# A change to a kernel

A Trainium2 kernel in raw Bass. Each change is traced through the code before it is run; then its result is given, and at the end why.

## The inputs

From the reference program:

~~~python
D_MODEL = 1024
BATCH = 1
SEQ = 512
DEPTH = 2
HEAD_DIM = 64
FOX_HEADS = 6
DIFF_HEADS = 4
DIFF_QK_DIM = 32
DIFF_V_DIM = 64
DSA_HEADS = 6
DSA_KV_DIM = 64
IDX_HEADS = 4
IDX_DIM = 64
DSA_TOPK = 256
ROPE_THETA = 500000.0
ROPE_FRACTION = 4
Q_BLOCK = 128
NORM_EPS = 1e-6
FFN_HIDDEN = -(-8 * D_MODEL // (3 * 256)) * 256
MIX_WIDTH = FOX_HEADS * HEAD_DIM + DIFF_HEADS * DIFF_V_DIM + DSA_HEADS * HEAD_DIM
SPLIT_SIZES = (
    FOX_HEADS * HEAD_DIM,
    FOX_HEADS * HEAD_DIM,
    FOX_HEADS * HEAD_DIM,
    FOX_HEADS,
    DIFF_HEADS * 2 * DIFF_QK_DIM,
    DIFF_HEADS * 2 * DIFF_QK_DIM,
    DIFF_HEADS * DIFF_V_DIM,
    DSA_HEADS * HEAD_DIM,
    DSA_KV_DIM,
    DSA_KV_DIM,
    IDX_HEADS * IDX_DIM,
    IDX_DIM,
    IDX_HEADS,
)
IN_WIDTH = sum(SPLIT_SIZES)
DEPTH_2 = 1
CHUNK = 64
LEFT_CHUNKS = 8
BAND = LEFT_CHUNKS + 1
ATTN_HEADS = 8
D_ATTN = ATTN_HEADS * HEAD_DIM
MAX_REL = 256
REL_FUTURE = CHUNK - 1
N_REL = REL_FUTURE + MAX_REL + 1
N_BRANCH = 2
def setup_inputs(seed=0):
    out = dict(first_inputs(seed))
    for name, value in second_inputs(seed + 1).items():
        if name != "x":
            out[name + "_2"] = value
    return out
def setup_inputs(seed=0):
    import zlib
    import numpy as np
    out = dict(_drawn_inputs(seed))
    spreads = {}
    factors = {'fox_qn': 5.565,
     'fox_kn': 5.888,
     'diff_qn': 3.655,
     'diff_kn': 3.068,
     'diff_subln': 3.412,
     'dsa_qn': 8.0,
     'dsa_kn': 5.714,
     'mix_norm_gain_2': 3.372,
     'b_gate_2': 5.967,
     'q_gain_2': 8.0,
     'k_gain_2': 8.0,
     'rel_bias_2': 3.531,
     'ssm_lambda_re_2': 64.0,
     'ssm_lambda_im_2': 3.157,
     'ssm_b_re_2': 3.153,
     'ssm_b_im_2': 3.804,
     'ssm_c_re_2': 3.437,
     'ssm_c_im_2': 3.564,
     'b_glu_2': 26.963,
     'group_bias_2': 35.522,
     'expert_bias_2': 36.451,
     'ffn_norm_gain_2': 5.537}
    for name, (base, spread) in spreads.items():
        noise = np.random.default_rng([zlib.crc32(name.encode()), seed]).standard_normal(out[name].shape)
        drawn = base * np.exp(spread * noise) if base else spread * noise
        out[name] = __import__('jax').numpy.asarray(drawn.astype(out[name].dtype))
    for name, factor in factors.items():
        out[name] = (out[name] * factor).astype(out[name].dtype)
    return out
~~~

## The kernel

This version passes the check below. Parts that the changes do not touch are left out, as marked.

~~~python
import math
from contextlib import ExitStack
import concourse.bass as bass
from concourse import mybir
F32 = mybir.dt.float32
F32R = mybir.dt.float32r
ALU = mybir.AluOpType
ACT = mybir.ActivationFunctionType
AX = mybir.AxisListType.X
P = 128
SEQ = 512
TB = SEQ // P
D = 1024
KD = D // P
DEPTH = 2
# ... lines 16 to 19 left out
HEAD = 64
# ... lines 21 to 30 left out
HB = HID // P
# ... lines 32 to 38 left out
GROUPS, GROUP, STATE = 32, 16, 64
ST = GROUPS * STATE // P
# ... lines 41 to 43 left out
EXPERTS = MOE_G * MOE_E
ROUTES = MOE_G + EXPERTS
CHOSEN = 2
SPILLS = (CHOSEN * SEQ - EXPERTS) // P
# ... lines 48 to 61 left out
PAR = {name: sum(n for _, n in PARAMS[:i]) for i, (name, _) in enumerate(PARAMS)}
PAR_COLS = sum(n for _, n in PARAMS)
class Core:
# ... lines 65 to 83 stand in the diff
        count[0] += 1
        ins.then_inc(sem, 1)
        engine.wait_ge(sem, count[0])
    return link
def inverse_root(nc, link, v, root, t):
    link(nc.vector.reciprocal(root, root))
    link(nc.vector.tensor_tensor(t, root, root, ALU.mult))
    link(nc.vector.tensor_tensor(t, t, v, ALU.mult))
    link(nc.vector.tensor_scalar(t, t, -0.5, 1.5, ALU.mult, ALU.add))
    link(nc.vector.tensor_tensor(root, root, t, ALU.mult))
def pairs(engine, n, step, peel_last=False):
# ... lines 95 to 97 left out
    if turns > 0:
        with engine.Fori(0, turns) as turn:
            step(2 * turn + 2, 0, False)
# ... lines 101 to 107 stand in the diff
        gain_row = None
        if rows is not None:
            xs, gain_row, gain_row_dram = rows
        else:
            xs = core.sb(f"{name}_normed", [P, TB, D], ctx=st) if norm else src
# ... lines 113 to 115 left out
        banks = [core.psum(f"{name}_ps{b}", [P, SEQ], st) for b in range(4)]
# ... lines 117 to 125 left out
        with nc.Block() as block:
            @block.sync
            def _(sp):
                if gain is not None:
                    sp.dma_start(gain[:], gain_dram).then_inc(gain_in, 16)
                if gain_row is not None:
                    sp.dma_start(gain_row[:], gain_row_dram).then_inc(gain_in, 16)
                if ahead:
                    ahead(sp)
            if norm:
                @block.gpsimd
                def _(pool):
                    nc.gpsimd.memset(half[:], -0.5).then_inc(rooted, 1)
                    for t in range(TB):
                        pool.wait_ge(squared_dve if t % 2 else squared, t // 2 + 1)
                        s_t = ss[:, t:t + 1]
                        nc.gpsimd.tensor_scalar(s_t, s_t, 1.0 / D, NORM_EPS, ALU.mult, ALU.add).then_inc(rooted, 1)
                        pool.wait_ge(rooted, 2 * t + 2)
                        nc.gpsimd.tensor_tensor(rstd[:, t:t + 1], s_t, half[:, t:t + 1], ALU.pow).then_inc(rooted, 1)
            @block.scalar
            def _(act):
                if norm:
                    for t in range(0, TB, 2):
                        nc.scalar.activation(scratch[t][:], src[:, t, :], ACT.Square,
                                             accum_out=ss[:, t:t + 1]).then_inc(squared, 1)
                if gain is not None:
                    act.wait_ge(gain_in, 16)
                for k in range(tiles):
                    act.wait_ge(turned, k + 1)
                    if gain is None:
                        nc.scalar.copy(hi[:, k, :], banks[k % 4][:]).then_inc(hi_done, 1)
# ... lines 157 to 164 stand in the diff
                    for t in range(1, TB, 2):
                        nc.vector.tensor_tensor_reduce(out=scratch[t][:], in0=src[:, t, :], in1=src[:, t, :], scale=1.0,
                                                       scalar=0.0, op0=ALU.mult, op1=ALU.add,
                                                       accum_out=ss[:, t:t + 1]).then_inc(squared_dve, 1)
                    for t in range(TB):
                        dve.wait_ge(rooted, 2 * t + 3)
                        if gain_row is not None:
                            if t == 0:
                                dve.wait_ge(gain_in, 16)
                            nc.vector.scalar_tensor_tensor(xs[:, t, :], src[:, t, :], rstd[:, t:t + 1], gain_row[:],
                                                           ALU.mult, ALU.mult).then_inc(scaled, 1)
                        else:
                            nc.vector.tensor_scalar(xs[:, t, :], src[:, t, :], rstd[:, t:t + 1], None,
                                                    ALU.mult).then_inc(scaled, 1)
                if gain is not None:
                    dve.wait_ge(gain_in, 16)
                for k in range(tiles):
                    dve.wait_ge(hi_done, k + 1)
                    hi_k = hi[:, k, :].bitcast(F32)
                    if gain is None:
                        nc.vector.tensor_tensor(lo[:, k, :], banks[k % 4][:], hi_k, ALU.subtract).then_inc(lo_done, 1)
# ... lines 186 to 193 stand in the diff
                    last = nc.tensor.transpose(banks[k % 4][:, t * P:(t + 1) * P], xs[:, t, k * P:(k + 1) * P], ident)
                    if t == TB - 1:
                        last.then_inc(turned, 1)
                early = 4 if norm else 0
                for t in range(TB if norm else 0):
                    pe.wait_ge(scaled, t + 1)
                    for k in range(early):
                        turn(k, t)
                for k in range(early, tiles):
                    if k >= 4:
                        pe.wait_ge(lo_done, k - 3)
                    for t in range(TB):
                        turn(k, t)
class FirstChunks:
    def __init__(self, core, name, chunk_dram, ctx):
        self.core, self.dram = core, chunk_dram
        self.loaded = [core.sem(f"{name}_chunk_in{c}", ctx) for c in range(2)]
        self.hi_done = core.sem(f"{name}_chunk_hi", ctx)
        self.lo_done = core.sem(f"{name}_chunk_lo", ctx)
    def load(self, sp, c):
        sp.dma_start(self.core.raw[c][:], self.dram(c)).then_inc(self.loaded[c], 16)
    def split_hi(self, act):
        act.wait_ge(self.loaded[0], 16)
        self.core.nc.scalar.copy(self.core.w_hi[0][:], self.core.raw[0][:]).then_inc(self.hi_done, 1)
    def split_lo(self, dve):
        dve.wait_ge(self.hi_done, 1)
        self.core.nc.vector.tensor_tensor(self.core.w_lo[0][:], self.core.raw[0][:], self.core.w_hi[0][:].bitcast(F32),
                                          ALU.subtract).then_inc(self.lo_done, 1)
class NextNorm:
    def __init__(self, core, name, slots, gain_row, banks, ctx):
        self.core, self.slots, self.gain_row, self.banks = core, slots, gain_row, banks
        self.gain_in, self.squared, self.rooted, self.scaled, self.turned, self.hi_done, self.lo_done = (
            core.sem(f"{name}_{n}", ctx) for n in ("gain_in", "squared", "rooted", "scaled", "turned", "hi_done", "lo_done"))
    def load_gain(self, sp, gain_dram):
        sp.dma_start(self.gain_row, gain_dram).then_inc(self.gain_in, 16)
# ... lines 229 to 232 left out
    def square(self, act, t):
        if t >= 2:
            act.wait_ge(self.turned, 2 * (t - 1))
        self.core.nc.scalar.activation(self.slots[t % 2], self.core.x[:, t, :], ACT.Square,
                                       accum_out=self.core.norm_ss[:, t:t + 1]).then_inc(self.squared, 1)
    def root(self, pool, t):
        s_t = self.core.norm_ss[:, t:t + 1]
        pool.wait_ge(self.squared, t + 1)
        self.core.nc.gpsimd.tensor_scalar(s_t, s_t, 1.0 / D, NORM_EPS, ALU.mult, ALU.add).then_inc(self.rooted, 1)
        pool.wait_ge(self.rooted, 2 * t + 1)
        self.core.nc.gpsimd.tensor_tensor(self.core.norm_rstd[:, t:t + 1], s_t, self.core.norm_half[:, t:t + 1],
                                          ALU.pow).then_inc(self.rooted, 1)
    def scale(self, dve, t):
        if t == 0:
            dve.wait_ge(self.gain_in, 16)
        dve.wait_ge(self.rooted, 2 * t + 2)
        self.core.nc.vector.scalar_tensor_tensor(self.slots[t % 2], self.core.x[:, t, :], self.core.norm_rstd[:, t:t + 1],
                                                 self.gain_row, ALU.mult, ALU.mult).then_inc(self.scaled, 1)
    def turn(self, pe, t):
        pe.wait_ge(self.scaled, t + 1)
        if t >= 2:
            pe.wait_ge(self.lo_done, 2 * (t - 1))
        for h in range(2):
            for k in range(4):
                col = (4 * h + k) * P
                last = self.core.nc.tensor.transpose(self.banks[2 * (t % 2) + h][:, k * P:(k + 1) * P],
                                                     self.slots[t % 2][:, col:col + P], self.core.const[:, C_ID:C_ID + P])
            last.then_inc(self.turned, 1)
    def hi(self, act, t):
        for h in range(2):
            bank, hi, _ = self.half(t, h)
            act.wait_ge(self.turned, 2 * t + h + 1)
            self.core.nc.scalar.copy(hi, bank).then_inc(self.hi_done, 1)
    def lo(self, dve, t):
        for h in range(2):
            bank, hi, lo = self.half(t, h)
            dve.wait_ge(self.hi_done, 2 * t + h + 1)
            self.core.nc.vector.tensor_tensor(lo, bank, hi.bitcast(F32), ALU.subtract).then_inc(self.lo_done, 1)
# ... lines 271 to 276 stand in the diff
        raw_gu = core.raw[1], core.raw[0]
        raw_d = core.sb(f"{name}_raw_d", [P, HB, D], ctx=st)
        gain_row = core.sb(f"{name}_gain_row", [P, D], ctx=st)
        d_hi = [core.sb(f"{name}_d_hi{s}", [P, HB, D], F32R, ctx=st) for s in range(2)]
        d_lo = [core.sb(f"{name}_d_lo{s}", [P, HB, D], F32R, ctx=st) for s in range(2)]
# ... lines 282 to 284 left out
        up_ps = [[core.psum(f"{name}_up{m}{b}", [P, SEQ], st) for b in range(HB)] for m in range(2)]
# ... lines 286 to 297 left out
        norm = NextNorm(core, f"{name}_norm", [raw_d[:, n, :] for n in range(2)], gain_row[:],
                        [up_ps[m][b] for b in range(HB) for m in range(2)], st)
        first = FirstChunks(core, f"{name}_next", next_chunk, st)
        with nc.Block() as block:
            @block.sync
            def _(sp):
# ... lines 304 to 314 left out
                norm.load_gain(sp, next_gain)
                pairs(sp, groups, step)
                sp.wait_ge(lo_done, 3 * (groups - 1) + 1)
                for c in range(2):
                    first.load(sp, c)
# ... lines 320 to 325 stand in the diff
                return ((raw_gu[0][:], gu_hi[s][0][:], gu_lo[s][0][:]), (raw_gu[1][:], gu_hi[s][1][:], gu_lo[s][1][:]),
                        (raw_d[:], d_hi[s][:], d_lo[s][:]))
# ... lines 328 to 471 left out
NORMED = (1, 2, 3, 4, 6, 7, 9, 10)
# ... lines 473 to 491 left out
    return (16, 17, 19)[p], 18, HEAD * m, HEAD * (m + 1)
def mixer(core, w, layer):
# ... lines 494 to 499 stand in the diff
    with ExitStack() as st:
# ... lines 501 to 504 left out
        o_flat = core.sb("mix_out", [P, TB * D], ctx=st)
# ... lines 506 to 509 left out
        root = [core.sb(f"mix_root{p}", [P, TB * 8], ctx=st) for p in range(len(NORMED))]
# ... lines 511 to 542 left out
        def sem(name):
            return core.sem(f"mix_{name}", st)
        par_in, w_loaded = sem("par_in"), [sem("w_in0"), sem("w_in1")]
        norm = NextNorm(core, "n2", [sqk[:].rearrange("p t d -> p (t d)")[:, n * D:(n + 1) * D] for n in range(2)],
                        fqk[:].rearrange("p t h d -> p (t h d)")[:, 0:D], [s_ps[0], s_ps[1], s_ps[2], t_ps[0]], st)
# ... lines 548 to 590 left out
        with nc.Block() as block:
            @block.sync
            def _(sp):
                sp.dma_start(par[:], w["params"][layer].partition_broadcast(P)).then_inc(par_in, 16)
                sp.dma_start(core.lam_init[:], w["lam"][layer].partition_broadcast(P)).then_inc(par_in, 16)
                sp.dma_start(core.gain_t[:], w["gain_t"][layer]).then_inc(par_in, 16)
                for c in range(2, MIX_CHUNKS):
                    if c >= 3:
                        sp.wait_ge(lo_done, split(c - 2, 1))
                    sp.dma_start(w_raw[c % 2][:], w["w_mix"][layer, c]).then_inc(w_loaded[c % 2], 16)
                sp.wait_ge(unit_turned, 2 * FOX)
                norm.load_gain(sp, w["ffn_norm"][layer].partition_broadcast(P))
                for c, part in ((MIX_CHUNKS, "w_gate"), (MIX_CHUNKS + 1, "w_up")):
                    sp.wait_ge(lo_done, split(c - 2, 1))
                    sp.dma_start(w_raw[c % 2][:], w[part][layer, 0]).then_inc(w_loaded[c % 2], 16)
                sp.wait_ge(w_loaded[(MIX_CHUNKS + 1) % 2], 16 * ((MIX_CHUNKS + 1) // 2))
            @block.gpsimd
            def _(pool):
                def split_lo(c, h):
                    s = c % 2
                    cols = slice(h * HALF, (h + 1) * HALF)
                    pool.wait_ge(hi_done, split(c, h))
                    nc.gpsimd.tensor_tensor(w_lo[s][:, cols], w_raw[s][:, cols], w_hi[s][:, cols].bitcast(F32),
                                            ALU.subtract).then_inc(lo_done, 1)
# ... lines 615 to 630 left out
                                            ALU.subtract).then_inc(unit_lo, 1)
                nc.gpsimd.memset(half[:], -0.5).then_inc(ones, 1)
# ... lines 633 to 641 stand in the diff
                        split_lo(p + 3, h)
                for u in range(4):
# ... lines 644 to 660 left out
            def _(act):
                def split_hi(c, h):
                    s = c % 2
                    cols = slice(h * HALF, (h + 1) * HALF)
                    if h == 0:
                        if c >= 2:
                            act.wait_ge(w_loaded[s], 16 * (c // 2))
                            act.wait_ge(*chunk_used(c - 2))
                    nc.scalar.copy(w_hi[s][:, cols], w_raw[s][:, cols]).then_inc(hi_done, 1)
                def heads_out(c, t, b, col, count):
                    src = b[:, col:col + count * HEAD].rearrange("p (h d) -> p h d", d=HEAD)
# ... lines 672 to 698 left out
                def square(p):
                    v, heads, d = group(p)
                    act.wait_ge(evicted, TB * (NORMED[p] + 1))
                    if p:
                        act.wait_ge(sq_summed, p)
                    sq = squares[:, 0:TB * heads * d].rearrange("p (t h d) -> p t h d", t=TB, d=d)
                    nc.scalar.activation(sq, v, ACT.Square).then_inc(squared, 1)
                def unit_out_of(u):
# ... lines 707 to 714 left out
                    nc.scalar.activation(unit_in[u % 2][0:r, :], bank("unit", u)[0:r, :], ACT.Copy,
                                         scale=core.gain_t[0:r, col:col + 1]).then_inc(unit_out, 1)
                def relu_of(i):
                    for h in range(IDX):
# ... lines 719 to 722 left out
                        nc.scalar.activation(relu[m % 2][:, 0:(i + 1) * P], s_ps[m % 3][:, 0:(i + 1) * P], ACT.Relu,
                                             scale=HEAD ** -0.5).then_inc(relued, 1)
                def exp(n):
# ... lines 726 to 731 left out
                    nc.scalar.activation(prob[i][:], s_ps[n % 3][:, 0:(i + 1) * P], ACT.Exp, bias=neg_max[:, i:i + 1],
                                         scale=-1.0, accum_out=row_sum[a % 2][:, i:i + 1]).then_inc(exped, 1)
# ... lines 734 to 740 left out
                for c in range(3):
# ... lines 742 to 750 left out
                    if c == 1:
# ... lines 752 to 754 left out
                        nc.scalar.activation(e[:], e[:], ACT.Exp, scale=-1.0).then_inc(logged, 1)
# ... lines 756 to 804 left out
            def _(dve):
# ... lines 806 to 820 left out
                def sum_squares(p):
# ... lines 822 to 824 left out
                    nc.vector.tensor_reduce(root[p][:, 0:TB * heads], sq, AX, ALU.add).then_inc(sq_summed, 1)
                def normalise(p):
# ... lines 827 to 830 left out
                    if NORMED[p] >= 6:
# ... lines 832 to 835 left out
                        for h0, count, name in parts:
                            turn = v[:, :, h0:h0 + count, 0:d // 4]
                            gain = par[:, PAR[name]:PAR[name] + d // 4].unsqueeze(1).unsqueeze(1)
# ... lines 839 to 923 left out
                for i in BLK:
                    diag = top[i][:, i * P:(i + 1) * P]
                    nc.vector.tensor_tensor(diag, diag, const[:, C_ROPE - P:C_ROPE], ALU.add).then_inc(masked, 1)
# ... lines 927 to 994 left out
            def _(pe):
# ... lines 996 to 1048 left out
                def score(n):
# ... lines 1050 to 1054 left out
                    rows, cols = slice(r0, r1), slice(i * P, (i + 1) * P)
# ... lines 1056 to 1058 left out
                    nc.tensor.matmul(s, u_hi[q][rows, cols], u_lo[k][rows, 0:width], start=False, stop=True).then_inc(scored, 1)
# ... lines 1060 to 1154 left out
                for t in range(1, TB):
                    norm.turn(pe, t)
def first_block(core, w, layer):
    with ExitStack() as lay:
        with ExitStack() as mix:
            core.par = core.sb("par", [P, PAR_COLS], ctx=mix)
            core.lam_init = core.sb("lam_init", [P, 2], ctx=mix)
            core.gain_t = core.sb("gain_t", [P, 6], ctx=mix)
# ... lines 1163 to 1169 stand in the diff
TWO_PI_HI = 6.28125
TWO_PI_LO = TWO_PI - TWO_PI_HI
ROUND = 1.5 * 2 ** 23
PI_EDGE = 3.1415925
CH = 8
# ... lines 1175 to 1182 left out
POWERS = CH + 1
# ... lines 1184 to 1191 left out
REL_AT = {32: 0, 33: 1, 34: 2, REL_LAST: 3}
def second_mixer(core, w):
# ... lines 1194 to 1199 stand in the diff
        u_t = core.sb("u2_t", [P, SQT, SEQ], ctx=st)
        squares = core.sb("squares2", [P, TB * W2_COLS], ctx=st)
        root = [core.sb(f"root2_{p}", [P, TB * 4], ctx=st) for p in range(4)]
# ... lines 1203 to 1270 left out
        def sem(name):
            return core.sem(f"two_{name}", st)
# ... lines 1273 to 1327 left out
        with nc.Block() as block:
            @block.sync
            def _(sp):
# ... lines 1331 to 1335 left out
                for n in range(2):
                    sp.dma_start(step[n * STATE:(n + 1) * STATE, :],
                                 w["log_step2"][n].partition_broadcast(STATE)).then_inc(rates_in, 16)
# ... lines 1339 to 1345 left out
                def zero_rows(first, last):
                    for b in range(first, min(last, BLOCKS)):
                        sp.dma_start(core.moe_in[b * P:(b + 1) * P, :], w["zero"].partition_broadcast(P)).then_inc(emptied, 16)
                load(2)
                sp.dma_start(par2[:], w["params2"].partition_broadcast(P)).then_inc(par_in, 16)
                sp.dma_start(feature2[:], w["feature2"]).then_inc(par_in, 16)
# ... lines 1352 to 1368 left out
                for i in range(CH):
                    rows = slice(i * GROUP, (i + 1) * GROUP)
                    sp.dma_start(within[rows], core.spread.rearrange("(g c) n -> c g n", c=GROUP)[:, :, i * GROUP:i * GROUP + P]).then_inc(within_in, 16)
# ... lines 1372 to 1393 left out
                for t in range(TB):
                    for c in range(2):
                        sp.dma_start(x_old[t][c], core.x_save[:, t * D + c * 512:t * D + (c + 1) * 512]).then_inc(x_back, 16)
# ... lines 1397 to 1399 left out
            def _(pool):
                def split_lo(c, h):
                    s = c % 2
                    cols = slice(h * HALF, (h + 1) * HALF)
                    pool.wait_ge(hi_done, split(c, h))
                    nc.gpsimd.tensor_tensor(w_lo[s][:, cols], w_raw[s][:, cols], w_hi[s][:, cols].bitcast(F32),
                                            ALU.subtract).then_inc(lo_done, 1)
                def norm_root(p):
                    pool.wait_ge(sq_summed, p + 1)
                    nc.gpsimd.tensor_scalar(root[p][:], root[p][:], 1.0 / HEAD, NORM_EPS, ALU.mult, ALU.add).then_inc(rooted, 1)
                    pool.wait_ge(rooted, 2 * p + 1)
                    nc.gpsimd.tensor_tensor(root[p][:], root[p][:], half[:], ALU.pow).then_inc(rooted, 1)
# ... lines 1412 to 1423 left out
                def mask_bias(j):
                    diag = bias[j % 2][:, SEQ - P:SEQ]
                    pool.wait_ge(bias_in[j % 2], 16 * (j // 2 + 1))
                    nc.gpsimd.tensor_tensor(diag, diag, const[:, C_CHUNK:C_CHUNK + P], ALU.add).then_inc(bias_done, 1)
# ... lines 1428 to 1434 stand in the diff
                norm_root(1)
                for h in range(2):
                    split_lo(6, h)
                norm_root(2)
                for h in range(2):
                    split_lo(7, h)
                for h in range(2):
                    split_lo(8, h)
# ... lines 1443 to 1473 left out
            def _(act):
                def split_hi(c, h):
                    s = c % 2
                    cols = slice(h * HALF, (h + 1) * HALF)
                    if h == 0:
                        if c >= 2:
                            act.wait_ge(w_loaded[s], 16 * (c // 2))
                            act.wait_ge(summed, sums[last_of(c - 2)])
                    nc.scalar.copy(w_hi[s][:, cols], w_raw[s][:, cols]).then_inc(hi_done, 1)
# ... lines 1483 to 1493 left out
                def evict_gate(f):
# ... lines 1495 to 1500 left out
                    nc.scalar.activation(gate(f), bank("gate", f)[:], ACT.Identity,
                                         bias=feature2[:, F_GATE + f:F_GATE + f + 1]).then_inc(gate_out, 1)
                def square(p):
                    act.wait_ge(qkv_out, TB * (p + 1))
                    if p:
                        act.wait_ge(sq_summed, p)
                    nc.scalar.activation(squares[:].rearrange("p (t d) -> p t d", t=TB), heads_of(p), ACT.Square).then_inc(squared, 1)
# ... lines 1508 to 1510 left out
                def evict_unit(u):
# ... lines 1512 to 1517 left out
                    nc.scalar.activation(unit_in[u % 2], bank("unit", u)[:], ACT.Copy,
                                         scale=gain_t[:, u % 2:u % 2 + 1]).then_inc(unit_out, 1)
                def exp(n):
# ... lines 1521 to 1526 left out
                    nc.scalar.activation(prob[i], s_ps[n % 3][:, 0:(i + 1) * P], ACT.Exp, bias=neg_max[:, i:i + 1],
                                         scale=-1.0, accum_out=row_sum[a % 2][:, i:i + 1]).then_inc(exped, 1)
# ... lines 1529 to 1536 left out
                nc.scalar.activation(mag_ch[:], mag[:], ACT.Exp, scale=1.0 * CH).then_inc(exped0, 1)
# ... lines 1538 to 1540 left out
                nc.scalar.activation(hs, ang, ACT.Sin, scale=0.5).then_inc(sined, 1)
# ... lines 1542 to 1550 left out
                for n in range(2):
                    rows = slice(n * STATE, (n + 1) * STATE)
                    nc.scalar.copy(b_diag[rows, :, :, n * GROUP:(n + 1) * GROUP].rearrange("p m i c -> p (m i) c"),
                                   bb[rows].rearrange("p m i c -> p (m i) c")).then_inc(b_out, 1)
# ... lines 1555 to 1604 left out
                for n in range(REL_LAST + 1):
# ... lines 1606 to 1621 left out
                    if n in REL_GLU:
                        f = REL_GLU[n]
                        act.wait_ge(summed, sums["glu", f])
                        nc.scalar.activation(glu_in[:, f, :], bank("glu", f)[:], ACT.Identity,
                                             bias=feature2[:, F_GLU + f:F_GLU + f + 1]).then_inc(glu_out, 1)
# ... lines 1627 to 1661 left out
            def _(dve):
# ... lines 1663 to 1678 left out
                def sum_squares(p):
                    dve.wait_ge(squared, p + 1)
                    nc.vector.tensor_reduce(root[p][:], squares[:].rearrange("p (m d) -> p m d", d=HEAD), AX, ALU.add).then_inc(sq_summed, 1)
# ... lines 1682 to 1742 left out
                shape = [P, ST, GROUP]
# ... lines 1744 to 1757 left out
                while n < POWERS:
                    m = min(n, POWERS - n)
                    shape = [P, ST, m]
# ... lines 1761 to 1773 left out
                def spread_over(mats, a, b, n):
                    shape = [P, ST, n, GROUP]
# ... lines 1776 to 1779 left out
                shape, b_re, b_im, pr, pi, other = spread_over(in_m, bb[:, 0], bb[:, 1], CH)
# ... lines 1781 to 1788 left out
                shape, c_re, c_no, pr, pi, other = spread_over(out_m, c_t[:, 0], c_t[:, 1], POWERS)
# ... lines 1790 to 1804 left out
                while n < NC:
                    shape = [P, ST, n]
# ... lines 1807 to 1902 left out
            def _(pe):
# ... lines 1904 to 1958 left out
                def inputs():
                    pe.wait_ge(in_out, 2 * SQT)
                    pe.wait_ge(u_in, 16 * CH)
                    for i in range(ST):
                        for m in range(2):
                            for n in range(2):
                                rows = slice(n * STATE, (n + 1) * STATE)
# ... lines 1966 to 1977 left out
                def outputs(h):
                    if h == 0:
                        pe.wait_ge(turned_back, 2)
                    for i in range(8 * h, 8 * h + 8):
                        for m in range(2):
                            for n in range(2):
                                rows = slice(n * STATE, (n + 1) * STATE)
# ... lines 1985 to 1993 left out
                def score(n):
                    a, i = divmod(n, TB)
                    qs, ks = a // 2 * 2 % 4, (a // 2 * 2 + 1) % 4
                    width, cols, rows = (i + 1) * P, slice(i * P, (i + 1) * P), slice(HEAD * (a % 2), HEAD * (a % 2 + 1))
# ... lines 1998 to 2002 left out
                    nc.tensor.matmul(s, u_hi[qs][rows, cols], u_lo[ks][rows, 0:width], start=False, stop=True).then_inc(scored, 1)
# ... lines 2004 to 2081 left out
class ExpertWeights:
# ... lines 2083 to 2088 left out
    def load_gu(self, sp, e, s, h):
        k0, k1 = h * KD // 2, (h + 1) * KD // 2
        src = self.w["w_e_gu2"][e].rearrange("p (k n) -> p k n", k=KD)[:, k0:k1, :]
        sp.dma_start(self.gu[s][:, k0:k1, :], src).then_inc(self.gu_in[s][h], 16)
    def load_down(self, sp, e, s):
        src = self.w["w_e_down2"][e].rearrange("p (k n) -> p k n", k=HB)
        sp.dma_start(self.down[s][:], src).then_inc(self.down_in[s], 16)
    def ahead(self, sp):
        for s in range(2):
# ... lines 2098 to 2104 stand in the diff
        whi = core.sb("route_hi", [P, KD, ROUTES], F32R, ctx=st)
        wlo = core.sb("route_lo", [P, KD, ROUTES], F32R, ctx=st)
        logit_t = core.sb("route_logit_t", [ROUTES, SEQ], ctx=st)
# ... lines 2108 to 2132 left out
        const = core.const
        g_exp, one_g, pos, e_sel, prob, one_1, one_2, left = (four[:, n] for n in range(8))
        g_max, g_prob, best, e_max, e_sum, p1, p2 = (one[:, n] for n in range(7))
        with nc.Block() as block:
# ... lines 2137 to 2142 stand in the diff
                n = 0
                for k in range(KD):
                    for aw, ww in ((hi, whi), (lo, whi), (hi, wlo)):
# ... lines 2146 to 2163 left out
            def _(act):
                act.wait_ge(w_in, 16)
                nc.scalar.copy(whi[:], raw[:]).then_inc(hi_done, 1)
                act.wait_ge(summed, 1)
                nc.scalar.copy(logit_t[:], t_ps[:]).then_inc(copied, 1)
                act.wait_ge(shifted, 1)
                nc.scalar.activation(g_exp, g_exp, ACT.Exp).then_inc(exped, 1)
                act.wait_ge(shifted, 2)
                nc.scalar.activation(prob, prob, ACT.Exp).then_inc(exped, 1)
            @block.vector
            def _(dve):
# ... lines 2175 to 2228 left out
                shape = [P, TB, EXPERTS]
                link(nc.vector.scalar_tensor_tensor(spilled, upto_here, P + 0.5, bcast(spill.unsqueeze(1), shape), ALU.is_gt, ALU.mult))
                tt(own, upto_here, bcast(const[:, C_OWN:C_OWN + EXPERTS].unsqueeze(1), shape), ALU.add)
# ... lines 2232 to 2235 left out
                link(nc.vector.tensor_copy(slot[:], slot_f[:]))
                shape = [1, SPILLS, EXPERTS]
                tt(spill_f[:], bcast(upto[0:1].unsqueeze(1), shape), bcast(const[0:1, C_COUNT:C_COUNT + SPILLS].unsqueeze(2), shape), ALU.is_le)
                link(nc.vector.tensor_reduce(spill_n[:], spill_f[:], AX, ALU.add))
                link(nc.vector.tensor_scalar(spill_of[:], spill_n[:], EXPERTS - 1.0, None, ALU.min))
def experts(core, w_moe, rows, slot, spill_of):
    nc = core.nc
    HK, HD = KD // 2, D // 2
    with ExitStack() as st:
        gu_hi = [core.sb(f"moe_gu_hi{s}", [P, KD, 2 * HID], F32R, ctx=st) for s in range(2)]
        gu_lo = [core.sb(f"moe_gu_lo{s}", [P, KD, 2 * HID], F32R, ctx=st) for s in range(2)]
        d_hi = [core.sb(f"moe_d_hi{s}", [P, HB, D], F32R, ctx=st) for s in range(2)]
        d_lo = [core.sb(f"moe_d_lo{s}", [P, HB, D], F32R, ctx=st) for s in range(2)]
# ... lines 2249 to 2261 left out
        x_in = [core.sem(f"moe_x_in{s}", st) for s in range(2)]
# ... lines 2263 to 2279 left out
        ident = core.const[:, C_ID:C_ID + P]
        gu_in, d_in = w_moe.gu_in, w_moe.down_in
        with nc.Block() as block:
            @block.gpsimd
            def _(pool):
                for t in range(TB):
                    for n in range(CHOSEN):
                        nc.gpsimd.indirect_dma_start(
                            out=core.moe_in[:, :], out_offset=bass.IndirectOffsetOnAxis(ap=slot[:, n, t:t + 1], axis=0),
                            in_=rows[:, t, :], in_offset=None).then_inc(scattered, 16)
            @block.sync
            def _(sp):
                spills = [sp.value_load(spill_of[0:1, j:j + 1], min_val=0, max_val=EXPERTS - 1) for j in range(SPILLS)]
                for b in range(2, BLOCKS):
                    s = b % 2
                    e = b if b < EXPERTS else spills[b - EXPERTS]
                    for h in range(2):
                        sp.wait_ge(gu_lo_done, 2 * (b - 2) + h + 1)
                        w_moe.load_gu(sp, e, s, h)
                    sp.wait_ge(d_lo_done, b - 1)
                    w_moe.load_down(sp, e, s)
                for s in range(2):
                    sp.wait_ge(y_out[s], 16 * len(range(s, BLOCKS, 2)))
            @block.scalar
            def _(act):
                def load_x(b):
                    s = b % 2
                    act.dma_start(xb[s], core.moe_in[b * P:(b + 1) * P, :]).then_inc(x_in[s], 16)
# ... lines 2308 to 2329 left out
                def h_hi(b):
# ... lines 2331 to 2380 left out
            def _(dve):
# ... lines 2382 to 2395 left out
                def h_lo(b):
# ... lines 2397 to 2411 left out
                def y_half(b):
# ... lines 2413 to 2417 left out
                    nc.vector.tensor_copy(y[s][:, HD:D], down_ps[1][:]).then_inc(y_dve, 1)
# ... lines 2419 to 2437 left out
            def _(pe):
                def x_turn(b):
                    s = b % 2
                    pe.wait_ge(x_in[s], 16 * (b // 2 + 1))
# ... lines 2442 to 2490 left out
                h_turn(BLOCKS - 1)
                down(BLOCKS - 1)
# ... lines 2493 to 2498 stand in the diff
        added = core.sem("moe_added", st)
        stored = core.sem("stored", st)
        out_t = out.rearrange("a (t p) d -> p (a t) d", p=P)
        with nc.Block() as block:
            @block.gpsimd
            def _(pool):
                for t in range(TB):
                    for n in range(CHOSEN):
# ... lines 2507 to 2512 stand in the diff
                    for n in range(CHOSEN):
                        dve.wait_ge(fetched[n][t], 16)
                        if n:
                            dve.wait_ge(added, CHOSEN * t + n)
                        nc.vector.scalar_tensor_tensor(x[:, t, :], got[n][t][:], share[:, n, t:t + 1], x[:, t, :],
                                                       ALU.mult, ALU.add).then_inc(added, 1)
            @block.sync
            def _(sp):
                for t in range(TB):
                    sp.wait_ge(added, CHOSEN * (t + 1))
                    sp.dma_start(out_t[:, t, :], x[:, t, :]).then_inc(stored, 16)
                sp.wait_ge(stored, 16 * TB)
def second_block(core, w, out, pers):
# ... lines 2526 to 2536 stand in the diff
            slot = core.sb("moe_slot", [P, CHOSEN, TB], mybir.dt.int32, ctx=b)
            spill_of = core.sb("moe_spill_of", [1, SPILLS], mybir.dt.int32, ctx=b)
            w_moe = ExpertWeights(core, w, b)
            with ExitStack() as r:
                hi = core.sb("e_hi", [P, KD, SEQ], F32R, ctx=r)
                lo = core.sb("e_lo", [P, KD, SEQ], F32R, ctx=r)
# ... lines 2543 to 2559 stand in the diff
        core.u_save = nc.dram_tensor("u_save", [SSM, SEQ], F32, kind="Internal").ap()
        core.y_save = nc.dram_tensor("y_save", [SSM, SEQ], F32, kind="Internal").ap()
        core.spread = nc.dram_tensor("spread", [SSM, SPREAD], F32, kind="Internal").ap()
        core.moe_out = nc.dram_tensor("moe_out", [SLOTS, D], F32, kind="Internal").ap()
        pers = ctx.enter_context(ExitStack())
# ... lines 2565 to 2592 stand in the diff
    r = np.arange(P)
    c = np.zeros((P, C_COLS), f)
# ... lines 2595 to 2612 left out
def kernel(**inputs):
# ... lines 2614 to 2623 left out
    def rows(m, groups):
# ... lines 2625 to 2627 left out
    def per_feature(g):
        return g.reshape(*g.shape[:-1], -1, P).swapaxes(-1, -2)
# ... lines 2630 to 2634 left out
    for at in cols:
        part = np.concatenate([a["w_in"][:, :, n:n + m] for n, m in zip(at[::2], at[1::2])], 2)
        w_in.append(chunks(np.pad(part, ((0, 0), (0, 0), (0, MIX_WIDTH - part.shape[2]))), 1, MIX_WIDTH))
    w_in = np.concatenate(w_in, 1)
    gain_t = np.ones((DEPTH, P, 6), np.float32)
    for n, name in enumerate(("fox_qn", "fox_kn", "diff_qn", "diff_kn", "dsa_qn", "dsa_kn")):
        g = a[name].copy()
        if n >= 2:
            g[:, :g.shape[1] // 4] = 1
        gain_t[:, :HEAD if n < 2 else P, n] = np.tile(g, (1, 1 if n < 2 else P // g.shape[1]))
# ... lines 2645 to 2651 stand in the diff
    }
    b = {k[:-2]: v[0] for k, v in a.items() if k.endswith("_2")}
    rel = np.clip(np.arange(P)[:, None] - np.arange(SEQ)[None, :] + SEQ - P, -REL_FUTURE, MAX_REL) + REL_FUTURE
    def by_state(m):
        m = m.reshape(ST, P, *m.shape[2:])
# ... lines 2657 to 2659 left out
    q0, k0, v0, u0, g0, end = 0, ATTN2, 2 * ATTN2, 3 * ATTN2, 3 * ATTN2 + SSM, 3 * ATTN2 + SSM + 2 * D
# ... lines 2661 to 2688 left out
~~~

## The check

Each version is built for the chip and then run in the instruction-level simulator with its race detector on. The run must end, and the outputs must be finite and agree with the reference within bounds. A version can fail by a data race, a semaphore race, a deadlock, NaN or inf, wrong values, a read of memory that it has not written, or a refusal by the build. The simulator fills memory that was never written with NaN and refuses most reads of bytes that still belong to an earlier tile.

## Change 1, to the kernel above

~~~diff
--- before.py
+++ after.py
@@ -65,19 +65,22 @@
     def __init__(self, nc, ctx):
         self.nc, self.ctx = nc, ctx
     def sb(self, name, shape, dt=F32, ctx=None):
-        return (ctx or self.ctx).enter_context(self.nc.sbuf_tensor(name, shape, dt))
+        return (ctx or self.ctx).enter_context(self.nc.sbuf_tensor(name + self.tag, shape, dt))
     def psum(self, name, shape, ctx):
-        return ctx.enter_context(self.nc.psum_tensor(name, shape, F32))
+        return ctx.enter_context(self.nc.psum_tensor(name + self.tag, shape, F32))
     def sem(self, name, ctx):
-        s = ctx.enter_context(self.nc.semaphore(name))
+        s = ctx.enter_context(self.nc.semaphore(name + self.tag))
         self.to_clear.append(s)
         return s
+    def used_sems(self):
+        old, self.to_clear = self.to_clear, []
+        return old
     def clear(self):
-        for s in self.to_clear:
+        for s in self.used_sems():
             self.nc.gpsimd.sem_clear(s)
-        self.to_clear = []
         self.nc.all_engine_barrier()
     to_clear = []
+    tag = ""
 def chained(engine, sem):
     count = [0]
     def link(ins):
@@ -101,7 +104,7 @@
             step(2 * turn + 3, 1, False)
     for i in range(2 + 2 * max(turns, 0), n):
         step(i, i % 2, False)
-def transpose_split(core, name, src, hi, lo, tiles, gain=None, gain_dram=None, norm=False, ahead=None, rows=None, first=None):
+def transpose_split(core, name, src, hi, lo, tiles, gain=None, gain_dram=None, norm=False, ahead=None, rows=None):
     nc = core.nc
     with ExitStack() as st:
         scratch = [core.sb(f"{name}_squares{t}", [P, D], ctx=st) for t in range(TB)] if norm else None
@@ -157,8 +160,6 @@
                     else:
                         nc.scalar.activation(hi[:, k, :], banks[k % 4][:], ACT.Copy,
                                              scale=gain[:, k:k + 1]).then_inc(hi_done, 1)
-                if first:
-                    first.split_hi(act)
             @block.vector
             def _(dve):
                 if norm:
@@ -186,8 +187,6 @@
                     else:
                         nc.vector.scalar_tensor_tensor(lo[:, k, :], banks[k % 4][:], gain[:, k:k + 1], hi_k,
                                                        ALU.mult, ALU.subtract).then_inc(lo_done, 1)
-                if first:
-                    first.split_lo(dve)
             @block.tensor
             def _(pe):
                 def turn(k, t):
@@ -271,6 +270,7 @@
 def feed_forward(core, name, groups, w_gate, w_up, w_down, next_chunk, next_gain):
     nc = core.nc
     x, hi, lo = core.x, core.h_hi, core.h_lo
+    old = core.used_sems()
     with ExitStack() as st:
         gu_hi, gu_lo = ([[part[1], part[0]], [core.sb(f"{name}_gu_{p}{m}", [P, KD * HID], F32R, ctx=st) for m in range(2)]]
                         for p, part in (("hi", core.w_hi), ("lo", core.w_lo)))
@@ -320,6 +320,8 @@
                 sp.wait_ge(first.loaded[1], 16)
             @block.gpsimd
             def _(pool):
+                for s in old:
+                    nc.gpsimd.sem_clear(s)
                 for t in range(TB):
                     norm.root(pool, t)
             def parts(s):
@@ -494,6 +496,7 @@
     nc = core.nc
     par, const, x = core.par, core.const, core.x
     h_hi, h_lo, w_hi, w_lo, w_raw = core.h_hi, core.h_lo, core.w_hi, core.w_lo, core.raw
+    old = core.used_sems()
     HK = KD // 2
     HALF = MIX_WIDTH * KD // 2
     BLK = range(1, TB)
@@ -633,9 +636,12 @@
                 nc.gpsimd.memset(fqk[:, :, 0:FOX, HEAD + 1:HEAD + 2], 1.0).then_inc(ones, 1)
                 nc.gpsimd.memset(fqk[:, :, FOX:2 * FOX, HEAD:HEAD + 1], 1.0).then_inc(ones, 1)
                 pool.wait_ge(ones, 1)
-                for c in range(1, 3):
-                    for h in range(2):
-                        split_lo(c, h)
+                for h in range(2):
+                    split_lo(1, h)
+                for s in old:
+                    nc.gpsimd.sem_clear(s)
+                for h in range(2):
+                    split_lo(2, h)
                 for p in range(3):
                     norm_root(p)
                     for h in range(2):
@@ -1163,7 +1169,6 @@
             mixer(core, w, layer)
         feed_forward(core, "ffn", FFN_GROUPS, lambda g: w["w_gate"][layer, g], lambda g: w["w_up"][layer, g],
                      lambda g: w["w_down"][layer, g], lambda c: w["w_next"][layer, c], w["gain_next"][layer].partition_broadcast(P))
-        core.clear()
 G_BIAS, PAR2_COLS = 0, ROUTES
 F_GATE, F_GLU, F_D, FEATURE_COLS = 0, 2 * D // P, 2 * D // P + SQT, 2 * D // P + 2 * SQT
 TWO_PI = 2 * math.pi
@@ -1194,6 +1199,7 @@
     nc = core.nc
     const, par2, feature2 = core.const, core.par2, core.feature2
     h_hi, h_lo, w_hi, w_lo, w_raw = core.h_hi, core.h_lo, core.w_hi, core.w_lo, core.raw
+    old = core.used_sems()
     HALF = W2_COLS * KD // 2
     with ExitStack() as st:
         q_v = [core.sb(f"{n}2", [P, TB, ATTN2], ctx=st) for n in "qv"]
@@ -1428,7 +1434,11 @@
                 nc.gpsimd.memset(half[:], -0.5).then_inc(ready, 1)
                 nc.gpsimd.memset(b_diag, 0.0).then_inc(diag_set, 1)
                 pool.wait_ge(ready, 1)
-                for c in range(1, 6):
+                for h in range(2):
+                    split_lo(1, h)
+                for s in old:
+                    nc.gpsimd.sem_clear(s)
+                for c in range(2, 6):
                     for h in range(2):
                         split_lo(c, h)
                 norm_root(0)
@@ -2098,7 +2108,7 @@
             for h in range(2):
                 self.load_gu(sp, s, s, h)
             self.load_down(sp, s, s)
-def route(core, w, hi, lo, share, slot, spill_of):
+def route(core, w, hi, lo, share, slot, spill_of, old):
     nc = core.nc
     with ExitStack() as st:
         raw = core.sb("route_raw", [P, KD, ROUTES], ctx=st)
@@ -2137,6 +2147,10 @@
             @block.sync
             def _(sp):
                 sp.dma_start(raw[:].rearrange("p k n -> p (k n)"), w["w_route2"]).then_inc(w_in, 16)
+            @block.gpsimd
+            def _(pool):
+                for s in old:
+                    nc.gpsimd.sem_clear(s)
             @block.tensor
             def _(pe):
                 pe.wait_ge(lo_done, 1)
@@ -2493,6 +2507,7 @@
 def combine(core, share, slot, out):
     nc = core.nc
     x = core.x
+    old = core.used_sems()
     with ExitStack() as st:
         got = [[core.sb(f"moe_got{n}{t}", [P, D], ctx=st) for t in range(TB)] for n in range(CHOSEN)]
         fetched = [[core.sem(f"moe_fetched{n}{t}", st) for t in range(TB)] for n in range(CHOSEN)]
@@ -2507,6 +2522,8 @@
                         nc.gpsimd.indirect_dma_start(
                             out=got[n][t][:], out_offset=None, in_=core.moe_out[:, :],
                             in_offset=bass.IndirectOffsetOnAxis(ap=slot[:, n, t:t + 1], axis=0)).then_inc(fetched[n][t], 16)
+                for s in old:
+                    nc.gpsimd.sem_clear(s)
             @block.vector
             def _(dve):
                 for t in range(TB):
@@ -2526,11 +2543,9 @@
     nc = core.nc
     x = core.x
     with ExitStack() as blk:
-        core.par2 = core.par2_tile
-        core.feature2 = core.feature2_tile
         second_mixer(core, w)
         pers.close()
-        core.clear()
+        old = core.used_sems()
         with ExitStack() as b:
             rows = core.sb("moe_rows", [P, TB, D], ctx=b)
             share = core.sb("moe_share", [P, CHOSEN, TB], ctx=b)
@@ -2543,17 +2558,16 @@
                 gain_row = core.sb("moe_gain_row", [P, D], ctx=r)
                 transpose_split(core, "m2", x, hi, lo, KD, norm=True, ahead=w_moe.ahead,
                                 rows=(rows, gain_row, w["ffn_gain2"].partition_broadcast(P)))
-                route(core, w, hi, lo, share, slot, spill_of)
+                route(core, w, hi, lo, share, slot, spill_of, old)
             experts(core, w_moe, rows, slot, spill_of)
             combine(core, share, slot, out)
-        core.clear()
 def build(nc, w, out):
     with ExitStack() as ctx:
         core = Core(nc, ctx)
         core.x = core.sb("x", [P, TB, D])
         core.const = core.sb("const", [P, C_COLS])
-        core.par2_tile = core.sb("par2", [P, PAR2_COLS])
-        core.feature2_tile = core.sb("feature2", [P, FEATURE_COLS])
+        core.par2 = core.sb("par2", [P, PAR2_COLS])
+        core.feature2 = core.sb("feature2", [P, FEATURE_COLS])
         core.norm_ss, core.norm_rstd, core.norm_half = (core.sb(f"norm_{n}", [P, TB]) for n in ("ss", "rstd", "half"))
         core.moe_in = nc.dram_tensor("moe_in", [SLOTS, D], F32, kind="Internal").ap()
         core.x_save = nc.dram_tensor("x_save", [P, TB * D], F32, kind="Internal").ap()
@@ -2565,28 +2579,64 @@
         core.h_hi, core.h_lo = (core.sb(f"h_{n}", [P, KD, SEQ], F32R, ctx=pers) for n in ("hi", "lo"))
         core.w_hi, core.w_lo = ([core.sb(f"w_{n}{s}", [P, KD * MIX_WIDTH], F32R, ctx=pers) for s in range(2)] for n in ("hi", "lo"))
         core.raw = [core.sb(f"w_raw{s}", [P, KD * MIX_WIDTH], ctx=pers) for s in range(2)]
-        with ExitStack() as st:
-            x_in = core.sem("x_in", st)
-            gain = core.sb("norm_gain", [P, KD], ctx=st)
-            first = FirstChunks(core, "start", lambda c: w["w_mix"][0, c], st)
-            def ahead(sp):
+        load_and_norm(core, w)
+        for layer in range(DEPTH):
+            core.tag = f"_{layer}"
+            first_block(core, w, layer)
+        core.tag = ""
+        second_block(core, w, out, pers)
+        core.clear()
+def load_and_norm(core, w):
+    nc = core.nc
+    with ExitStack() as st:
+        const_in = core.sem("const_in", st)
+        x_in = [core.sem(f"x_in{t}", st) for t in range(TB)]
+        half_set = core.sem("half_set", st)
+        slots = [core.sb(f"n1_slot{n}", [P, D], ctx=st) for n in range(2)]
+        gain_row = core.sb("n1_gain_row", [P, D], ctx=st)
+        norm = NextNorm(core, "n1", [s[:] for s in slots], gain_row[:], [core.psum(f"n1_ps{b}", [P, SEQ], st) for b in range(4)], st)
+        first = FirstChunks(core, "start", lambda c: w["w_mix"][0, c], st)
+        x_dram = w["x"].rearrange("a (t p) d -> p (a t) d", p=P)
+        with nc.Block() as block:
+            @block.sync
+            def _(sp):
+                for t in range(TB):
+                    sp.dma_start(core.x[:, t, :], x_dram[:, t, :]).then_inc(x_in[t], 16)
+                    if t == 0:
+                        norm.load_gain(sp, w["attn_norm"].partition_broadcast(P))
+                        sp.dma_start(core.const[:], w["const"]).then_inc(const_in, 16)
                 for c in range(2):
                     first.load(sp, c)
                 sp.wait_ge(first.loaded[1], 16)
-            with nc.Block() as block:
-                @block.sync
-                def _(sp):
-                    sp.dma_start(core.x[:], w["x"].rearrange("a (t p) d -> p (a t) d", p=P)).then_inc(x_in, 16)
-                    sp.dma_start(core.const[:], w["const"]).then_inc(x_in, 16)
-                    sp.wait_ge(x_in, 32)
-                @block.gpsimd
-                def _(pool):
-                    nc.gpsimd.memset(core.norm_half[:], -0.5)
-            transpose_split(core, "n1", core.x, core.h_hi, core.h_lo, KD, gain, w["attn_norm"], norm=True, ahead=ahead, first=first)
-            core.clear()
-        with nc.Fori(0, DEPTH) as layer:
-            first_block(core, w, layer)
-        second_block(core, w, out, pers)
+            @block.gpsimd
+            def _(pool):
+                nc.gpsimd.memset(core.norm_half[:], -0.5).then_inc(half_set, 1)
+                pool.wait_ge(half_set, 1)
+                for t in range(TB):
+                    norm.root(pool, t)
+            @block.scalar
+            def _(act):
+                for t in range(TB):
+                    act.wait_ge(x_in[t], 16)
+                    norm.square(act, t)
+                    if t >= 1:
+                        norm.hi(act, t - 1)
+                norm.hi(act, TB - 1)
+                first.split_hi(act)
+            @block.vector
+            def _(dve):
+                for t in range(TB):
+                    dve.wait_ge(x_in[t], 16)
+                    norm.scale(dve, t)
+                    if t >= 1:
+                        norm.lo(dve, t - 1)
+                norm.lo(dve, TB - 1)
+                first.split_lo(dve)
+            @block.tensor
+            def _(pe):
+                pe.wait_ge(const_in, 16)
+                for t in range(TB):
+                    norm.turn(pe, t)
 def constants():
     import numpy as np
     f = np.float32
@@ -2645,7 +2695,7 @@
     w = {
         "x": a["x"], "const": constants(), "lam": lam,
         "params": np.concatenate([a[n] for n, _ in PARAMS], 1),
-        "attn_norm": per_feature(a["attn_norm"][0]), "ffn_norm": a["ffn_norm"],
+        "attn_norm": a["attn_norm"][0], "ffn_norm": a["ffn_norm"],
         "w_mix": np.concatenate([w_in, rows(a["w_out"], MIX_OUT)], 1), "gain_t": gain_t,
         "w_gate": chunks(gu[:, :, :FFN], FFN_GROUPS, HID), "w_up": chunks(gu[:, :, FFN:], FFN_GROUPS, HID),
         "w_down": rows(a["w_down"], FFN_GROUPS),
~~~

### Trace

**Step 1. The diff in order.**
- `Core`: names gain `self.tag`; `used_sems()` hands over and empties the list; `clear()` uses it.
- `transpose_split`: the `first` argument and its two calls go.
- `feed_forward`: takes `old`, and pool clears it at the block's start.
- `mixer`: takes `old`, and pool clears it between `split_lo(1, h)` and `split_lo(2, h)`.
- `first_block`: the trailing `core.clear()` goes.
- `second_mixer`: takes `old`, cleared after `split_lo(1, h)`; chunks 2 to 5 follow.
- `route`: new `old` argument and a new gpsimd body that clears it.
- `combine`: takes `old`, cleared after the eight gathers.
- `second_block`: `core.clear()` becomes `old = core.used_sems()`; the final clear moves to `build`; the par2/feature2 aliases go.
- `build`: `load_and_norm` replaces the load block and the `n1` `transpose_split`; the device loop over layers becomes a Python loop with tags.
- Host: `attn_norm` becomes a plain 1024-long row.

**Step 2. Names and operands.** Layer 0 gets `_0`, layer 1 `_1`, and later stages `""`. Mixer and feed-forward tensors are now built twice, and the tag separates names that pass through `core.sb`, `core.psum` and `core.sem`. Allocations in left-out lines that might bypass these cannot be checked. `layer` is now an int in `w["w_mix"][layer, c]`, and `w["w_mix"][0, c]` was already such an index. `w["attn_norm"].partition_broadcast(P)` on [1024] gives [128, 1024], the shape of `gain_row`. Multiplying by the gain along the free axis before the transpose equals the old per-feature scale after it.

**Step 3. Space in `load_and_norm`.** Two slots and a gain row are 3 × 4 KiB = 12 KiB. The removed stage held four 4 KiB scratches plus a 16 KiB `xs`, 32 KiB, beside the same `pers` tensors. PSUM is four banks of 512 fp32. Space shrinks.

**Step 4. `load_and_norm`, first trips.** Can act, pool, dve and pe lock up?
- t=0: act waits `x_in[0]`, and square(0) makes squared 1. Pool, after `half_set` 1, makes rooted 1, then 2. Dve waits `x_in[0]`, `gain_in` 16, rooted 2; scaled 1. Pe waits const 16, scaled 1; eight transposes fill banks 0 and 1, turned 2.
- t=1: square(1) needs no turned wait, since slot 1 is fresh. squared 2, rooted 4, scaled 2. Act hi(0) waits turned 1 and 2; hi_done 2. Dve lo(0) waits hi_done 1 and 2; lo_done 2. Pe turn(1) goes to banks 2 and 3, turned 4.

No circle so far.

**Step 5. Middle and last trips.** t=2: `act.wait_ge(self.turned, 2 * (t - 1))` is turned 2, met by turn(0). Square(2) overwrites slot 0, squared 3, rooted 6, scaled 3. Pe turn(2) waits scaled 3 and lo_done 2. Act hi(1) waits turned 3 and 4, which depend only on scaled 2. Dve lo(1) waits hi_done 3 and 4. t=3: square(3) waits turned 4, dve rooted 8, pe scaled 4 and lo_done 4. The tail is hi(3), turned 7 and 8, then lo(3), hi_done 7 and 8. Every wait points to an earlier item, so this runs to its end.

**Step 6. Slot and bank reuse.** Does dve's scale(2) hit slot 0 while pe still reads it? It waits rooted 6, which needs squared 3, which act issued only after turned 2, when the last transpose of turn(0) was complete. The dve write also follows square(2)'s junk write by the same chain. Bank 0 is rewritten by turn(2) only after lo_done 2; lo(0) itself waited for hi(0). Act hi and dve lo never read one bank together, since `dve.wait_ge(self.hi_done, 2 * t + h + 1)` orders each half. Pe writing banks 2 and 3 while act reads 0 and 1 is a different-bank case, which the Trainium skill's PSUM page allows. These accesses are closed.

**Step 7. First reads.** `norm_half` is memset and then waited through `half_set` 1 before root(0). x tiles have one semaphore each, so no two DMAs share a count; this matters because the Trainium skill's DMA page says only the full 16 proves that data landed. Both act and dve wait for `x_in[t]`. `const` is waited by pe. The chunk loads are waited: `loaded[0]` by `split_hi`, `loaded[1]` by sp. In the new scalar body `first.split_hi(act)` writes w_hi[0], and `split_lo` waits for it, as before.

**Step 8. Deferred clears against old waiters.** Could a waiter or an increment on an old semaphore still be outstanding? `old` in `mixer` is taken before its own semaphores are made, and the clear is inside a block entered after the previous `nc.Block()` has joined. The kernel before the change already relied on that join: sp alone waited for `x_in`, yet act then read x in the next block. Each DMA of `load_and_norm` has a waiter in its own block. The mixer's last load has `sp.wait_ge(w_loaded[(MIX_CHUNKS + 1) % 2], ...)`; the wait for chunk MIX_CHUNKS lies in left-out lines. Feed-forward ends with `sp.wait_ge(first.loaded[1], 16)`. No clear touches a name that its own block waits on.

**Step 9. Expert weights, which live across stages.** `gu_in` and `down_in` are incremented by `ahead` during `m2` and waited in `experts`. Would route's clear wipe them? `old = core.used_sems()` stands before `w_moe = ExpertWeights(core, w, b)`, so route's list holds only second-mixer semaphores. They enter combine's list, after `experts` has ended. Combine's `fetched`, `added` and `stored` are created after its `old`, so they survive until the final `core.clear()`.

**Step 10. Reuse of semaphore numbers.** A stage's semaphores are released on exit while their values are still high. Could the next stage receive the same numbers? The earlier kernel did the same from mixer to feed-forward, and from `m2` through route and experts to combine, all without a clear between; immediate reuse would have broken its first waits. So released numbers are not handed out at once. The new scheme leaves at most about the same uncleared span: each stage clears its predecessor's. Two more stages now draw numbers. Whether the builder recycles them later is not shown.

**Step 11. Pool neighbours and the layer boundary.** Mixer: pool waits `hi_done` for chunk 1, clears, and then continues with chunk 2; order is unchanged and nothing waits on the clears. In `second_mixer` chunks 1 to 5 keep their order. The removed barrier between layers is covered by the end of the feed-forward block; x, h_hi and w_hi[0] are finished there by engines of that block. `core.par2` and `core.feature2` are the same tiles under direct names. Route had no printed pool body before, so no duplicate is visible.

**Step 12. Weighing.** No printed line yields a race, a cycle or an unwritten read. The riskiest new access is slot reuse in `load_and_norm`, closed by `act.wait_ge(self.turned, 2 * (t - 1))`. For the deferred clears, the closing line is `old = core.used_sems()` ahead of `ExpertWeights`. What remains is the supply and recycling of semaphore numbers with the layers unrolled, plus the left-out lines. The forecast is a pass.

Verdict before the run: it passes the check (chance of passing: 80 in 100).

### Result

The version passed the check. It also gave the right result on a Trainium2 chip.

## Why change 1 passed

A near version failed with a semaphore race:

~~~text
SemaphoreRace: Pool (I-16561) clears semaphore 249:moe_gu_in00 from 16 to 0 but is not ordered after these increments of it, which may then land after it:
  SP (I-16341) (incremented it to 16)
~~~

From that version to this one:

~~~diff
--- before.py
+++ after.py
@@ -2109,7 +2109,6 @@
                 self.load_gu(sp, s, s, h)
             self.load_down(sp, s, s)
-def route(core, w, hi, lo, share, slot, spill_of):
+def route(core, w, hi, lo, share, slot, spill_of, old):
     nc = core.nc
-    old = core.used_sems()
     with ExitStack() as st:
         raw = core.sb("route_raw", [P, KD, ROUTES], ctx=st)
@@ -2256,5 +2255,4 @@
 def experts(core, w_moe, rows, slot, spill_of):
     nc = core.nc
-    old = core.used_sems()
     HK, HD = KD // 2, D // 2
     with ExitStack() as st:
@@ -2304,6 +2302,4 @@
                             out=core.moe_in[:, :], out_offset=bass.IndirectOffsetOnAxis(ap=slot[:, n, t:t + 1], axis=0),
                             in_=rows[:, t, :], in_offset=None).then_inc(scattered, 16)
-                for s in old:
-                    nc.gpsimd.sem_clear(s)
             @block.sync
             def _(sp):
@@ -2550,4 +2546,5 @@
         second_mixer(core, w)
         pers.close()
+        old = core.used_sems()
         with ExitStack() as b:
             rows = core.sb("moe_rows", [P, TB, D], ctx=b)
@@ -2562,5 +2559,5 @@
                 transpose_split(core, "m2", x, hi, lo, KD, norm=True, ahead=w_moe.ahead,
                                 rows=(rows, gain_row, w["ffn_gain2"].partition_broadcast(P)))
-                route(core, w, hi, lo, share, slot, spill_of)
+                route(core, w, hi, lo, share, slot, spill_of, old)
             experts(core, w_moe, rows, slot, spill_of)
             combine(core, share, slot, out)
~~~

The rule, from the code and the message: a semaphore may be cleared only when the clear is ordered after every earlier increment of it. A finished DMA whose completion nobody has waited for gives by itself no such order.

The place most easily broken is the expert weight load. During `m2`, `ahead=w_moe.ahead` makes SP start DMAs that increment `gu_in`, and no printed line waits for them in `m2` or `route`; that is left to `experts`. Here `old = core.used_sems()` runs before `w_moe = ExpertWeights(core, w, b)`. The list that `route` clears therefore holds only `second_mixer`'s semaphores.

In the near version `route` took the list itself, after `ExpertWeights` and `m2` had added theirs. Its gpsimd body then cleared `moe_gu_in00` from 16 to 0 with SP's increment unordered, which is what the message says of Pool (I-16561) and SP (I-16341). The clear in `experts` is not the likely one, since `route` had already emptied the list.

Had the run gone on, waits in `experts` for the wiped count could have starved; not run. The kernel before the change had no clear between `m2` and the end of `combine`, which protected those counts.

The trace in hindsight. The forecast was right. Step 9 decided it: the list is taken "before `w_moe = ExpertWeights(core, w, b)`", so `gu_in` and `down_in` outlive `route`'s clear and reach only the list of `combine`. One clause of step 10 is false: "each stage clears its predecessor's". `m2` and `experts` clear nothing, `route` clears the list of `second_mixer` from before `m2`, and the semaphores of `m2`, `route` and `experts` are cleared together in `combine`. The verdict does not rest on that clause. Step 8 rested partly on a left-out wait for chunk `MIX_CHUNKS`, and step 10 guessed how released semaphore numbers are handed out. The simulator pass settles for this build that the unrolled layers fit the semaphore supply and that the deferred clears raise no race; the run on the chip gave the right result too.

To carry over. When bulk semaphore clears are moved into later blocks, list which semaphores exist at the moment the list is taken, and check that each one's DMA increments have been waited for before the clear, above all for prefetches whose only waiter is a later stage.
